# A change to a kernel

A Trainium2 kernel in raw Bass. Each change is traced through the code before it is run; then its result is given, and at the end why.

## The inputs

From the reference program:

~~~python
D_MODEL = 1024
BATCH = 1
SEQ = 512
DEPTH = 2
HEAD_DIM = 64
N_TOK_HEADS = 12
N_KV_HEADS = 3
GQA_GROUP = N_TOK_HEADS // N_KV_HEADS
N_MEM_HEADS = 4
N_MEM = 256
Q_W = N_TOK_HEADS * HEAD_DIM
KV_W = N_KV_HEADS * HEAD_DIM
QM_W = N_MEM_HEADS * HEAD_DIM
IN_W = Q_W + 2 * KV_W + QM_W
MIX_WIDTH = Q_W + QM_W
D_FF = -(-8 * D_MODEL // (3 * 256)) * 256
N_MIXERS = 3
BLOCK = 128
A_RADIUS = 128
C_GROUPS = ((128, 1), (512, 4), (2048, 16))
ROPE_THETA = 500000.0
ROPE_DIMS = HEAD_DIM // 4
AXIAL_THETA = 10000.0
GRID_W = 64
EPS = 1e-6
N_A = (DEPTH + 2) // N_MIXERS
N_B = (DEPTH + 1) // N_MIXERS
ATTN_SCALE = HEAD_DIM ** -0.5
DEPTH_2 = 1
RW_HEADS = 8
RW_HEAD_DIM = 64
RW_DIM = RW_HEADS * RW_HEAD_DIM
W_LORA = 64
A_LORA = 64
G_LORA = 128
GN_EPS = 64e-5
MLA_HEADS = 8
QK_NOPE = 64
QK_ROPE = 32
V_HEAD = 64
Q_LORA = 384
KV_LORA = 256
ROPE_THETA_2 = 10000.0
Q_BLOCK = 128
N_GROUPS = 4
EXPERTS_PER_GROUP = 8
N_EXPERTS = N_GROUPS * EXPERTS_PER_GROUP
TOP_K = 2
D_EXPERT = 256
def setup_inputs(seed=0):
    out = dict(first_inputs(seed))
    for name, value in second_inputs(seed + 1).items():
        if name != "x":
            out[name + "_2"] = value
    return out
def setup_inputs(seed=0):
    import zlib
    import numpy as np
    out = dict(_drawn_inputs(seed))
    spreads = {}
    factors = {'mem_norm_g': 2.865,
     'attn_sink': 8.0,
     'qk_norm_g': 7.762,
     'g_ffn_post': 2.87,
     'mix_norm_g_2': 5.446,
     'rw_w_up_2': 27.824,
     'rw_a0_2': 5.454,
     'rw_k_k_2': 24.824,
     'rw_k_a_2': 3.383,
     'rw_gn_w_2': 46.59,
     'rw_gn_b_2': 55.077,
     'mla_g_qa_2': 8.0,
     'mla_g_kva_2': 7.623,
     'ffn_norm_g_2': 14.521,
     'moe_b_group_2': 38.606,
     'moe_b_router_2': 44.701,
     'final_norm_g_2': 7.788}
    for name, (base, spread) in spreads.items():
        noise = np.random.default_rng([zlib.crc32(name.encode()), seed]).standard_normal(out[name].shape)
        drawn = base * np.exp(spread * noise) if base else spread * noise
        out[name] = __import__('jax').numpy.asarray(drawn.astype(out[name].dtype))
    for name, factor in factors.items():
        out[name] = (out[name] * factor).astype(out[name].dtype)
    return out
~~~

## The kernel

This version passes the check below. Parts that the changes do not touch are left out, as marked.

~~~python
from contextlib import ExitStack, nullcontext
import numpy as np
import concourse.bass as bass
from concourse import mybir
F32 = mybir.dt.float32
I32 = mybir.dt.int32
F32R = mybir.dt.float32r
U32 = mybir.dt.uint32
ALU = mybir.AluOpType
ACT = mybir.ActivationFunctionType
AX = mybir.AxisListType.X
P = 128
NT = 4
S = 512
D = 1024
NB = 24
# ... lines 17 to 21 left out
CONST = {}
def const_table():
    parts, at = [], [0]
# ... lines 25 to 49 left out
    up = lambda n: (sc // (2 * n) == tc // (2 * n)) & (sc % (2 * n) < n) & (tc % (2 * n) >= n)
# ... lines 51 to 85 left out
    last = None
class Mark:
    counting = True
    def __init__(self, sem, by, step=1):
        self.sem, self.by, self.step, self.n, self.at = sem, by, step, 0, {}
    def up(self, *name):
        self.n += self.step
        self.at[name] = self.n
        self.by.last = (self.sem, self.n)
        return self.sem, self.step
    def __getitem__(self, name):
        name = name if isinstance(name, tuple) else (name,)
        return self.sem, (self.at.get(name, self.step) if Mark.counting else self.at[name])
def build(nc, I, out, hn_scr, y_scr, x_scr, consts):
    with ExitStack() as ctx:
        marks = []
        def mark(name, by, step=1):
            marks.append(Mark(ctx.enter_context(nc.semaphore(name)), by, step))
            return marks[-1]
        pe, vec, act, pool, queue = [Order() for _ in range(5)]
        AR_N = 53200
        arena_at = -(-nc.sbuf_base // 32) * 32
        arena = ctx.enter_context(nc.sbuf_tensor("arena", [P, AR_N], F32))
        ps = [ctx.enter_context(nc.psum_tensor(f"ps{i}", [P, 512], F32))[:, :] for i in range(8)]
        def place(name, col, n, dt=F32):
            assert 0 <= col and col + n <= AR_N, (name, col, n)
            if dt == F32:
                return arena[:, col:col + n]
            return nc.alloc_sbuf_tensor_at(name, [P, n], dt, offset=arena_at + 4 * col)[:, :]
# ... lines 115 to 120 left out
        X = i4(Xf)
# ... lines 122 to 125 left out
        C = place("C", top, NCONST)
        k_ = lambda n: C[:, CONST[n][0]:CONST[n][1]]
        ident = k_("ident")
# ... lines 129 to 138 left out
        def small(n):
            stp[0] += n
            assert stp[0] <= 900
            return st[:, stp[0] - n:stp[0]]
        U0 = -(-(st0 + 900) // 8) * 8
# ... lines 144 to 157 left out
        def at(name, col, n):
            assert col + n <= 27648, name
            return place(name, U0 + col, n)
# ... lines 161 to 169 left out
        def bank(e, key, by, step, of=allb):
            b = of.ids[of.n % len(of.ids)]
            of.n += 1
            if freed[b] is not None:
                e.wait_ge(*freed[b][0][freed[b][1]])
            freed[b] = (by, step)
            key = key if isinstance(key, tuple) else (key,)
            assert key not in seat or not Mark.counting, key
            seat[key] = b
            return ps[b]
        held = lambda *key: ps[seat.get(key, 0) if Mark.counting else seat[key]]
        def mm(e, o, l, r, start, stop):
            return e.matmul(o, l, r, start=start, stop=stop, skip_group_check=True)
# ... lines 183 to 278 left out
        def a_norm_tile(e, tag, i):
            src, nt, D_, scr, g, dst = NORMS[tag]
            e.activation(scr(i), src(i), ACT.Square, scale=float(D_ ** -0.5), accum_out=NS[tag][0][:, i:i + 1]).then_inc(
# ... lines 282 to 325 left out
        def a_split(e, hi, view, *name):
            e.wait_ge(*v_half[name])
            e.activation(view(hi[1]), view(hi[0]), ACT.Copy).then_inc(*a_half.up(*name))
# ... lines 329 to 356 left out
        def a_mkv_bank(e, l, i):
            e.wait_ge(*p_mkv["mkv", l, i])
            bk = held("mkv", l, i)
            e.activation(KM[:, i, :], bk[:, 0:256], ACT.Copy).then_inc(*a_mkv.up("km", l, i))
            e.activation(VM[:, i, :], bk[:, 256:512], ACT.Copy).then_inc(*a_mkv.up("vm", l, i))
# ... lines 362 to 380 left out
        def a_mkv_turn(e, l, i, hp):
            e.wait_ge(*p_mkv["kms", l, i, hp])
            e.activation(KMS[:, :, 2 * hp:2 * hp + 2, i * P:(i + 1) * P], held("kms", l, i, hp).rearrange(
                "p (v h q) -> p v h q", v=2, h=2), ACT.Copy).then_inc(*a_mkv.up("kms", l, i, hp))
# ... lines 385 to 547 left out
        def a_qkv_bank(e, l, i, c):
            c0, n = CHUNKS[c]
            e.wait_ge(*p_qkv["qkv", l, i, c])
            e.activation(QKV[:, i, c0:c0 + n], held("qkv", l, i, c)[:, 0:n], ACT.Copy).then_inc(*a_qkv.up("out", l, i, c))
# ... lines 552 to 576 left out
        def v_head_norm(e, i):
# ... lines 578 to 586 left out
            e.tensor_scalar(ms, ms, 1 / 64.0, eps6, ALU.mult, ALU.add).then_inc(*v_qkv.up("mean", i))
# ... lines 588 to 603 left out
        def a_head_root(e, i):
            ms = TM[:, 0:15]
            e.wait_ge(*v_qkv["mean", i])
# ... lines 607 to 701 left out
        def a_divisors(e, u, last):
# ... lines 703 to 705 left out
            e.activation(RDEN, held("r", u["name"])[:, 0:256], ACT.Copy).then_inc(*a_att.up("r", u["name"]))
        def turned(u, k):
            return p_att[("turned", u["name"]) if k == u["n"] // P - 1 else ("t", u["name"], k)]
        def a_turns(e, u, old):
            if old:
                e.wait_ge(*p_att["pv", old])
            for k in range(u["n"] // P):
                if not on_vec(k):
                    e.wait_ge(*turned(u, k))
                    e.activation(u["pt"][:, k, :], held("t", u["name"], k), ACT.Copy).then_inc(*a_att.up("pt", u["name"], k))
# ... lines 716 to 781 left out
        def a_prepare(e, l, g, i):
# ... lines 783 to 786 left out
            e.activation(QST[:, gb, :, i * P:(i + 1) * P], held("q", l, g, i).rearrange("p (h q) -> p h q", h=4),
                         ACT.Copy).then_inc(*a_att.up("q", l, g, i))
            if g < 3:
                e.wait_ge(*p_att["k", l, g, i])
                e.activation(KST[:, gb, :, i * P:(i + 1) * P], held("k", l, g, i)[:, 0:256].rearrange(
                    "p (v q) -> p v q", v=2), ACT.Copy).then_inc(*a_att.up("k", l, g, i))
# ... lines 793 to 897 left out
        def v_post_step(e, tag, i, mean_beside=lambda: None, square_beside=lambda: None):
# ... lines 899 to 907 left out
            if i < NT:
                e.wait_ge(*g_pow[(*tag, i)])
                e.scalar_tensor_tensor(X[:, i], z["o"](i), RS[:, c], X[:, i], ALU.mult, ALU.add).then_inc(
# ... lines 911 to 915 left out
            if i < NT:
# ... lines 917 to 922 left out
                e.tensor_scalar(z["scr"](i), X[:, i], RS2[:, c], None, ALU.mult).then_inc(*v_post.up(*tag, "normed", i))
# ... lines 924 to 936 left out
        def a_post_step(e, tag, i):
            z = POST[tag]
            if i < NT:
                e.wait_ge(*v_post[(*tag, "sum", i)])
                e.wait_ge(*act.last)
                e.activation(z["junk"](i), X[:, i], ACT.Square, scale=1 / 32.0, accum_out=MS2[:, i:i + 1]).then_inc(
                    *a_post.up(*tag, "x", i))
            if i and z["split"]:
                hi = z["split"][0]
                for x in ((), (), (), range(NT))[i - 1] if tag == ("dn", 1) else (i - 1,):
                    e.wait_ge(*v_half[(*tag, x)])
                    e.activation(tile_of(x)(hi[1]), tile_of(x)(hi[0]), ACT.Copy).then_inc(*a_half.up(*tag, x))
# ... lines 949 to 1016 left out
        def a_o_high(e, l, i):
            e.wait_ge(*v_half["O", l, i])
            e.activation(tile_of(i)(T16r), tile_of(i)(T16f), ACT.Copy).then_inc(*a_half.up("O", l, i))
        def a_wo(e, l):
# ... lines 1021 to 1024 left out
            for k in range(4):
                e.wait_ge(*v_half["W", l, k])
                e.activation(WOH[l][k][1], WOH[l][k][0], ACT.Copy).then_inc(*a_half.up("W", l, k))
# ... lines 1028 to 1045 left out
        DN_K = [(0, 8), (8, 16), (16, 22)]
# ... lines 1047 to 1102 left out
        def p_down(e, l):
            tag = ("dn", l)
            def part(n, i, ks):
                q, h = n // 2, n % 2
                wv, ts = halves(DNJ(l, n)), slice(i * P, (i + 1) * P)
                for k in ks:
                    k_ = k - DN_K[q][0]
# ... lines 1110 to 1267 left out
        def a_columns(e):
            first = a_rows(e, 0)
            seen = 0
            for s4, (c0, nc_) in enumerate(ZC):
                for q in range(nc_):
# ... lines 1273 to 1281 left out
                    e.activation(ZI[:, c % 2, 1:513], held("z", c), ACT.Copy).then_inc(*a_z.up("zi", c))
# ... lines 1283 to 1340 left out
        def p_rows(e, j):
# ... lines 1342 to 1360 left out
            mm(e, bk, k_("bones"), T1, True, True).then_inc(*p_rw.up("bon", j))
            yield from (12, 13)
        def a_rows(e, j):
# ... lines 1364 to 1371 left out
            e.activation(T5, k0_, ACT.Copy, scale=gcol("rw_k_k_2")[:, js]).then_inc(*a_rw.up("kk1", j))
# ... lines 1373 to 1379 left out
            e.activation(T3, T1, ACT.Exp, scale=-1.0).then_inc(*a_rw.up("down", j))
# ... lines 1381 to 1387 left out
            e.wait_ge(*v_rw["at", j])
# ... lines 1389 to 1391 left out
        def v_rows(e, j):
# ... lines 1393 to 1399 left out
            e.tensor_tensor_scan(T1, k_("keep"), T0, 0.0, ALU.mult, ALU.add).then_inc(*v_rw.up("scan", j))
# ... lines 1401 to 1418 left out
            e.scalar_tensor_tensor(ARt[:, :, 0:128], v4(T0), -1.0, v4(T5), ALU.mult, ALU.mult).then_inc(*v_rw.up("at", j))
# ... lines 1420 to 1439 left out
        def p_group_norm(e, j):
            e.wait_ge(*v_rw["y", j, 1])
            bk = bank(e, ("mean", j), v_rw, ("yc", j), sideb)
            mm(e, bk, k_("bmean"), y_, True, True).then_inc(*p_rw.up("mean", j))
# ... lines 1444 to 1465 left out
        def v_group_norm(e, j):
            BON = SETS[j % 2][3]
            yield 1
            e.wait_ge(*p_rw["mean", j])
            e.tensor_tensor(yc, y_, held("mean", j), ALU.subtract).then_inc(*v_rw.up("yc", j))
# ... lines 1471 to 1527 left out
        def a_front(e, j):
# ... lines 1529 to 1531 left out
            for x, dst in enumerate((VT[j % 2], Kt, Bt)):
                e.wait_ge(*p_rw["T", j, x])
                e.activation(dst, v4(held("T", j, x)), ACT.Copy).then_inc(*a_rw.up("T", j, x))
# ... lines 1535 to 1537 left out
            e.activation(AU.rearrange("p (h m) n -> p m h n", h=2)[:, :, :, 0:64], halves_of(held("T", j, 3)), ACT.Copy).then_inc(
# ... lines 1539 to 1541 left out
            e.activation(AU[:, :, 64:128], i8(held("us", j)), ACT.Copy).then_inc(*a_rw.up("us", j))
            yield
        def v_front(e, j):
# ... lines 1545 to 1547 left out
            for mp in range(2):
                e.wait_ge(*p_rw["gm", j, mp])
                for hh in range(2):
                    e.tensor_tensor(GM[:, 4 * hh + 2 * mp:4 * hh + 2 * mp + 2, :],
                                    held("gm", j, mp, hh).rearrange("p (i n) -> p i n", i=2),
                                    k_("mgram").unsqueeze(1).broadcast_to((P, 2, 256)), ALU.mult).then_inc(
# ... lines 1554 to 1558 left out
            for hh in range(2):
                e.tensor_tensor(XX[:, 4 * hh:4 * hh + 4, 0:64], held("low", j, hh)[:, 0:256].rearrange("p (m n) -> p m n", m=4),
                                k_("low1").unsqueeze(1).broadcast_to((P, 4, 64)), ALU.mult).then_inc(*v_rw.up("low", j, hh))
            e.wait_ge(*v_rw["gm", j, 1, 1])
            e.tensor_tensor(XX[:, :, 64:128], GM[:, :, 0:64], k_("up1").unsqueeze(1).broadcast_to((P, 8, 64)), ALU.mult).then_inc(
# ... lines 1564 to 1566 left out
            e.tensor_tensor(XX.rearrange("p i (x n) -> p i x n", x=2), XX.rearrange("p i (x n) -> p i x n", x=2),
                            k_("ident64").unsqueeze(1).unsqueeze(1).broadcast_to((P, 8, 2, 64)), ALU.add).then_inc(
# ... lines 1569 to 1648 left out
        def a_middle(e, j):
            for lv in range(5):
                for q in range(2):
                    e.wait_ge(*p_rw["t1", j, lv, q])
                    e.activation(T1b[:, 4 * q:4 * q + 4, :], held("t1", j, lv, q)[:, 0:256].rearrange("p (i n) -> p i n", i=4),
                                 ACT.Copy).then_inc(*a_rw.up("t1", j, lv, q))
# ... lines 1655 to 1657 left out
            for q in range(2):
                e.wait_ge(*p_rw["pp", j, q])
                e.activation(PP[:, 4 * q:4 * q + 4, :], v4(held("pp", j, q)), ACT.Copy).then_inc(*a_rw.up("pp", j, q))
# ... lines 1661 to 1782 left out
        p_la, v_la, a_la = mark("la_bank", pe), mark("la_step", vec), mark("la_moved", act)
        KF = at("KF", 3200, 3072).rearrange("p (i h d) -> p i h d", i=4, h=8)
        YMT = k3(at("YMT", 6272, 2048))
        QS = at("QS", 8832, 3072).rearrange("p (i h d) -> p i h d", i=4, h=8)
        QTh, KTh = [at(n, c, 2048).rearrange("p (h t) -> p h t", h=4) for n, c in (("QTh", 11904), ("KTh", 13952))]
        VV = at("VV", 22016, 2048).rearrange("p (i h d) -> p i h d", i=4, h=8)
        TMP = at("TMP", 26112, 512)
        GX = both("GX", 0, 4096)
        YR = Z[:, 0:4, :]
        posf = small(4)
# ... lines 1793 to 1795 left out
        def v_angles(e):
# ... lines 1797 to 1806 left out
            e.tensor_tensor(a3(ang), posf.unsqueeze(2).broadcast_to((P, 4, 16)), k_("invf").unsqueeze(1).broadcast_to((P, 4, 16)),
# ... lines 1808 to 1810 left out
            e.tensor_scalar(nn, ang, float(1 / (2 * np.pi)), None, ALU.mult).then_inc(*mk)
# ... lines 1812 to 1819 left out
            c2 = float(np.float32(np.round((2 * np.pi - c1) * 2 ** 20) / 2 ** 20))
            c3 = float(2 * np.pi - c1 - c2)
# ... lines 1822 to 1836 left out
            e.tensor_scalar(nn, nn, -1.0, float(np.pi / 2), ALU.mult, ALU.add).then_inc(*mk)
# ... lines 1838 to 1890 left out
        def a_latent(e, other):
# ... lines 1892 to 1894 left out
            for name, dst, n in (("cq", CQ, 384), ("ck", CK, 288)):
                for i in range(NT):
                    if i % 2 == 0:
                        e.wait_ge(*p_la[name, i])
                        e.activation(dst[:, i, :], held(name, i)[:, 0:n], ACT.Copy).then_inc(*a_la.up(name, i))
# ... lines 1900 to 1907 left out
            for i in range(NT):
                e.wait_ge(*p_la["qu", i, 0])
                e.activation(QS[:, i, 0:4, :], held("qu", i, 0)[:, 0:384].rearrange("p (h d) -> p h d", h=4),
                             ACT.Copy).then_inc(*a_la.up("qu", i, 0))
            for i in range(NT):
                for h in range(2):
                    e.wait_ge(*p_la["kv", i, h])
                    b4 = held("kv", i, h).rearrange("p (h d) -> p h d", h=4)
                    e.activation(KF[:, i, 4 * h:4 * h + 4, 0:64], b4[:, :, 0:64], ACT.Copy).then_inc(*a_la.up("k", i, h))
                    e.activation(VV[:, i, 4 * h:4 * h + 4, :], b4[:, :, 64:128], ACT.Copy).then_inc(*a_la.up("v", i, h))
            for q in range(4):
                a_split(e, GX, chunk(1024 * q), "gx", q)
            for g in range(2):
                for s, dst in ((0, QTh), (1, KTh)):
                    for h in (0, 2):
                        e.wait_ge(*p_la["hT", g, s, h])
                        e.activation(dst[0:96, h, :], held("hT", g, s, h)[0:96, :], ACT.Copy).then_inc(
# ... lines 1925 to 1968 left out
        p_ga, v_ga, a_ga = mark("branch_bank", pe), mark("branch_step", vec), mark("branch_tanh", act)
        SG = at("SG", 12928, 2048).rearrange("p (b t) -> p b t", b=4)
        MH, ML = both("MH", U0 + 2048, 4096), both("ML", U0 + 8832, 4096)
        MT = k3(ML[0])
        HN = [at("HN0", 25600, 1024), PB2, at("HN2", 24576, 1024), at("HN3", 12928, 1024)]
        ms_n, rs_n = small(4), small(4)
        YLO = (both("YRL", U0, 2048), both("YML", U0 + 6272, 2048))
        YHI = [[both(f"YH{br}{k}", c, 512) for k, c in enumerate(cs)] for br, cs in enumerate((
            (U0 + 26624, U0 + 27136, U0 + 27648, U0 + 8320), (U0 + 26112, U0 + 24576, U0 + 25088, U0 + 25600)))]
# ... lines 1978 to 2075 left out
        p_ou, v_ou, a_ou = mark("out_bank", pe), mark("out_step", vec), mark("out_squared", act)
# ... lines 2077 to 2112 left out
        def v_out_stage(e):
# ... lines 2114 to 2116 left out
            for h in range(2):
                if h == 0:
                    v_take(e, OUTJ(1), 4096)
                for i in range(NT):
                    xs = X[:, i, 512 * h:512 * h + 512]
                    e.wait_ge(*p_ou["ou", h, i])
                    e.tensor_tensor(xs, xs, held("ou", h, i), ALU.add).then_inc(*v_ou.up("x", h, i))
                    if h:
# ... lines 2125 to 2128 left out
                        e.tensor_scalar(ms_n[:, c], ms_n[:, c], eps6, None, ALU.add).then_inc(*v_ou.up("mean", i))
                        e.wait_ge(*g_pow["hn", i])
                        e.tensor_scalar(HN[i], X[:, i], rs_n[:, c], None, ALU.mult).then_inc(*v_ou.up("hn", i))
# ... lines 2132 to 2136 left out
        def a_out_stage(e):
            a_take(e, OUTJ(1), 4096)
            for i in range(NT):
                e.wait_ge(*v_ou["x", 1, i])
                e.activation(HN[i], X[:, i], ACT.Square, scale=1 / 32.0, accum_out=ms_n[:, i:i + 1]).then_inc(*a_ou.up("sq", i))
# ... lines 2142 to 2147 left out
        p_ro, v_ro, a_ro = mark("router_bank", pe), mark("router_step", vec), mark("router_exp", act)
        RB = [at("RB0", 13952, 1408), at("RB1", 10368, 2560)]
# ... lines 2150 to 2159 left out
        TQ, POS = rbuf(1, 256, 2, 4), rbuf(1, 128, 4)
        CNT, XN, XEND, XSTA = [rbuf(1, 32) for _ in range(4)]
        OHP, OHB = at("OHP", 12928, 1024).rearrange("p (q i n) -> p q i n", q=2, i=4), rbuf(1, 192, 2, 4)
        C7, X7, XB = rbuf(1, 224), rbuf(1, 56).rearrange("p (j n) -> p j n", n=7), rbuf(1, 512)
        PS2, SQ2, G2, ISX, XB2, HX, HM, CM, CX, PRT, SLT = [rbuf(1, 8) for _ in range(11)]
        assert rp[0] <= 1408 and rp[1] <= 2560
        q4 = lambda ap: ap.rearrange("p (q i) -> p q i", q=2)
        ng, sg, gg, e2, w1, w2, dn = [small(4) for _ in range(7)]
# ... lines 2168 to 2173 stand in the diff
            e.wait_ge(*v_ou["h", i, 1])
            for k in range(8):
                t = mm(e, bk[:, 0:36], HT[:, k, i * P:(i + 1) * P], rw[:, k, :], k == 0, k == 7)
            t.then_inc(*p_ro.up("lg", i))
        def v_choose(e, i):
            def go(*name):
                e.wait_ge(*vec.last)
                return v_ro.up(*name)
            i4_, i32_ = k_("iota")[:, 0:4], k_("iota")[:, 0:32]
# ... lines 2183 to 2196 left out
            e.tensor_scalar(OG[:, i, :], i4_, F8[:, i, 0:1], None, ALU.is_equal).then_inc(*m)
            m = go()
            e.tensor_scalar(OM[:, i, :], OG[:, i, :], 1.0, -NEG, ALU.subtract, ALU.mult).then_inc(*m)
            e.tensor_tensor(g8(FMk[:, i, :]), g8(LG[:, i, :]), OG[:, i, :].unsqueeze(2).broadcast_to((P, 4, 8)),
                            ALU.mult).then_inc(*v_ro.up("own", i))
# ... lines 2202 to 2211 left out
            for q in range(2):
                e.tensor_scalar(OH[:, q, i, :], i32_, K2[:, 4 * q + i:4 * q + i + 1], None, ALU.is_equal).then_inc(
# ... lines 2214 to 2216 left out
        def p_router(e):
# ... lines 2218 to 2220 left out
            e.matmul(bk[:, 0:P], k_("triu"), MM_, start=True, stop=False, skip_group_check=True)
            for n in range(1, NT + 1):
                t = e.matmul(bk[:, 32 * n:160], k_("ones"), MM_[:, 0:NT + 1 - n, :], start=False, stop=n == NT,
# ... lines 2224 to 2235 left out
        def v_numbers(e, part, c0, n, read):
# ... lines 2237 to 2241 left out
            e.scalar_tensor_tensor(YPL[:, cs], k_("iota")[:, cs], 128.0, YPL[:, cs], ALU.mult, ALU.add).then_inc(
                *v_ro.up("y_block", c0))
            e.wait_ge(*vec.last)
            e.tensor_scalar(YIX[:, cs].bitcast(U32), YPL[:, cs], k_("tokid")[:, 0:1], 1024.0, ALU.add, ALU.add).then_inc(
# ... lines 2246 to 2253 left out
        def v_router(e):
# ... lines 2255 to 2265 left out
            def one_hot(part, q, c0, n, block):
                m = go("block", part, q)
                e.tensor_tensor(OHB[:, q, :, c0:c0 + n], k_("iota")[:, c0:c0 + n].unsqueeze(1).broadcast_to((P, NT, n)),
                                of(block, q, n), ALU.is_equal).then_inc(*m)
                m = go("ohb", part, q)
                e.tensor_tensor(OHB[:, q, :, c0:c0 + n], OHB[:, q, :, c0:c0 + n],
                                k_("tokid").unsqueeze(2).broadcast_to((P, NT, n)), ALU.mult).then_inc(*m)
            def one_hot_place(part, q, place_):
                e.tensor_tensor(OHP[:, q], k_("iota").unsqueeze(1).broadcast_to((P, NT, P)), of(place_, q, P),
                                ALU.is_equal).then_inc(*v_ro.up("ohp", part, q))
# ... lines 2276 to 2295 left out
            seven = k_("iota")[:, 1:8]
# ... lines 2297 to 2302 left out
            e.tensor_tensor_scan(XEND, k_("ones")[:, 0:32], XN, 0.0, ALU.mult, ALU.add).then_inc(*m)
# ... lines 2304 to 2313 left out
            e.tensor_tensor(PRT, PS2, G2, ALU.subtract).then_inc(*v_ro.up("within"))
# ... lines 2315 to 2319 left out
            e.scalar_tensor_tensor(CX, HX, -8.0, XB2, ALU.mult, ALU.add).then_inc(*m)
            e.tensor_tensor(HX, HX, HM, ALU.subtract).then_inc(*v_ro.up("hd"))
            m = go()
            e.scalar_tensor_tensor(CX, CX, 16.0, CM, ALU.add, ALU.subtract).then_inc(*m)
            e.tensor_tensor(HX, HX, ISX, ALU.mult).then_inc(*v_ro.up("hi"))
            m = go()
            e.tensor_tensor(CX, CX, ISX, ALU.mult).then_inc(*m)
            e.tensor_tensor(PRT, PRT, HX, ALU.add).then_inc(*v_ro.up("p1"))
            m = go()
            e.tensor_tensor(CX, CX, CM, ALU.add).then_inc(*m)
            e.tensor_tensor(PRT, PRT, HM, ALU.add).then_inc(*v_ro.up("p2"))
            m = go("place")
            e.tensor_scalar(PRT, PRT, 64.0, None, ALU.mult).then_inc(*m)
            for q in range(2):
                one_hot("more", q, 16, 8, CX)
            e.wait_ge(*p_ro["idx"])
            for q in range(2):
                one_hot_place("more", q, PRT)
        def v_router_end(e):
            def go(*name):
# ... lines 2340 to 2354 stand in the diff
            e.reciprocal(gg, sg).then_inc(*v_ro.up("gg"))
            e.wait_ge(*a_ro["e2"])
            e.tensor_scalar(w1, e2, 1.0, None, ALU.add).then_inc(*v_ro.up("w1"))
            m = go()
            e.reciprocal(w1, w1).then_inc(*m)
            m = go()
# ... lines 2361 to 2374 stand in the diff
        XG = [at("XG0", 25600, 1024), PB2]
        YB = [place("YB0", top + P + 2048, 1024), at("YB1", 24576, 1024)]
        XTm = [place(f"XTm{q}", top + P + 1024 * q, 1024).rearrange("p (k t) -> p k t", k=8) for q in range(2)]
# ... lines 2378 to 2383 stand in the diff
        def expert_weights(e, w, n, x):
            if n < 16:
                return w[expert_of(n, x)].rearrange("(p k) n -> p k n", p=P)
            j = n - 16 + 8 * x
            r = e.value_load(ebi[0:1, j:j + 1].bitcast(I32), min_val=0, max_val=31)
            return w[bass.ds(r, 1), :, :].rearrange("o (p k) n -> p (o k) n", p=P)
        def s_gate_up(e, u):
            if u >= RING:
                e.wait_ge(*p_mo["up", (u - RING) // 2])
            if u // 2 == LAST:
                s_gate_up_half(e, u, 0, d_gu[u % RING].up(u))
                return
            e.dma_start(WGU[u % RING].rearrange("p (k n) -> p k n", k=8), expert_weights(e, Wgu, u // 2, u % 2)).then_inc(
                *d_gu[u % RING].up(u))
        def s_gate_up_half(e, u, h, raised):
            ks = slice(4 * h, 4 * h + 4)
            e.dma_start(WGU[u % RING].rearrange("p (k n) -> p k n", k=8)[:, ks],
                        expert_weights(e, Wgu, u // 2, u % 2)[:, ks]).then_inc(*raised)
        def s_down(e, u):
            if u >= RING:
                e.wait_ge(*p_mo["down", (u - RING) // 2])
            e.dma_start(WDN[u % RING].rearrange("p (k n) -> p k n", k=2), expert_weights(e, Wdn, u // 2, u % 2)).then_inc(
                *d_dn[u % RING].up(u))
        def s_first_experts(e):
# ... lines 2408 to 2411 left out
            s_down(e, 0)
            s_down(e, 1)
# ... lines 2414 to 2417 left out
            s_down(e, 2)
            for u in (3, 4):
                s_gate_up(e, u)
                s_down(e, u)
# ... lines 2422 to 2425 left out
            e.wait_ge(*p_ro["more"])
            s_down(e, 5)
        def s_experts(e, n):
            for m in [n + 1] if n not in (15, NB - 1) else []:
                for u in (2 * m, 2 * m + 1):
                    if u >= RING:
                        s_gate_up(e, u)
# ... lines 2433 to 2440 stand in the diff
                for u in (32, 33):
                    s_gate_up(e, u)
            s_experts(e, n)
        def g_rows(e, n):
            if n >= 2:
                e.wait_ge(*p_mo["xT", n - 2, 1])
            if n == 16:
# ... lines 2448 to 2450 left out
        def p_expert_x(e, n):
            xg = XG[n % 2]
            for hf in range(2):
                bk = bank(e, ("xT", n, hf), v_mo, ("xT", n, hf))
# ... lines 2455 to 2457 left out
                t.then_inc(*p_mo.up("xT", n, hf))
        def v_expert_x(e, n):
            for hf in range(2):
                e.wait_ge(*p_mo["xT", n, hf])
                e.tensor_tensor(XTm[n % 2][:, 4 * hf:4 * hf + 4, :], k4(held("xT", n, hf)),
                                fg[:, 4 * hf:4 * hf + 4].unsqueeze(2).broadcast_to((P, 4, P)), ALU.mult).then_inc(
                    *v_mo.up("xT", n, hf))
# ... lines 2465 to 2473 stand in the diff
                e.wait_ge(*d_gu[u % RING][u])
            e.wait_ge(*v_mo["xT", n, 1])
            for k in range(8):
                for x in range(2):
                    if n == LAST and k == 4:
                        e.wait_ge(*d_half[x]["in"])
                    t = mm(e, bk[HALF[x], :], XTm[n % 2][:, k, HALF[x]], w[x][:, k, :], k == 0, k == 7)
            t.then_inc(*p_mo.up("up", n))
        def a_expert_up(e, n):
            e.wait_ge(*p_mo["up", n])
# ... lines 2484 to 2489 stand in the diff
            e.scalar_tensor_tensor(th, th, 1.0, bk[:, 0:256], ALU.add, ALU.mult).then_inc(*v_mo.up("silu", n))
            e.wait_ge(*vec.last)
            e.scalar_tensor_tensor(a, th, 0.5, bk[:, 256:512], ALU.mult, ALU.mult).then_inc(*v_mo.up("a", n))
        def p_expert_down(e, n):
            a, aT = ACTB[n % 2], AT_[n % 2]
            bk = bank(e, ("aT", n), a_mo, ("aT", n))
            e.wait_ge(*v_mo["a", n])
            for k in range(2):
                t = tr(e, bk[:, k * P:(k + 1) * P], a.rearrange("p (q k) -> p k q", k=2)[:, k, :])
            t.then_inc(*p_mo.up("aT", n))
            w = [WDN[(2 * n + x) % RING].rearrange("p (k n) -> p k n", k=2) for x in range(2)]
# ... lines 2501 to 2507 stand in the diff
                        t = mm(e, bk[HALF[x], :], aT[:, k, HALF[x]], w[x][:, k, 512 * h:512 * h + 512], k == 0, k == 1)
                t.then_inc(*p_mo.up(*(("down", n) if h else ("y", n))))
        def a_expert_down(e, n):
# ... lines 2511 to 2529 stand in the diff
            for n in range(n0, n1):
                expert and expert(e, n)
            for n in range(n0, min(n0 + 4, n1)):
                rows and rows(e, n)
            x and x(e, n0)
# ... lines 2535 to 2547 stand in the diff
                m.at["first",] = m.n
            e.wait_ge(*v_ro["eb"])
            e.wait_ge(*d_fill["all"])
            count = e.value_load(ebi[0:1, NX:NX + 1].bitcast(I32), min_val=0, max_val=NX)
            with e.If(count < 1):
                for m in ends:
                    e.wait_ge(m.sem, m.n)
                for m in own:
                    e.wait_ge(*m["first"])
                    e.sem_inc(m.sem, m.at.get(("last",), 0) - m.at["first",])
            with e.If(count > 0):
                blocks(e, 16, NB, **parts)
                for m in ends:
# ... lines 2561 to 2590 stand in the diff
                e.wait_ge(*a_fin["sq", i])
                e.tensor_scalar(ms_f[:, c], ms_f[:, c], eps6, None, ALU.add).then_inc(*v_fin.up("mean", i))
            def last(i):
# ... lines 2594 to 2615 stand in the diff
            last(2)
# ... lines 2617 to 2623 stand in the diff
            for i in range(NT):
                g_root(e, ms_f[:, i:i + 1], rs_f[:, i:i + 1], v_fin["mean", i], "final", i)
        def sync(e):
            for i in range(NT):
                e.dma_start(X[:, i], I["x"][0, i * P:(i + 1) * P, :]).then_inc(*d_x[i].up("all"))
            e.dma_start(C[:, 0:P], consts[:, 0:P]).then_inc(*d_first.up("ident"))
            rows, r0 = [], 0
            for name, l, n in GROWS:
# ... lines 2632 to 2660 left out
            for j in range(WOJ(0, 0), len(jobs)):
# ... lines 2662 to 2671 left out
                if j == ZJ[0] + 1:
                    e.wait_ge(*v_post["dn", 1, "sum", 3])
                    e.dma_start(x_scr.rearrange("(i p) d -> p i d", p=P), X).then_inc(*d_xio.up("out"))
            e.wait_ge(*p_ga["ga", 3, 1, 1])
            e.wait_ge(*d_xio["out"])
            e.dma_start(X, x_scr.rearrange("(i p) d -> p i d", p=P)).then_inc(*d_xio.up("in"))
# ... lines 2678 to 2680 left out
            for i in range(NT):
                e.wait_ge(*v_fin["out", i])
                e.dma_start(out_v[:, i, :], X[:, i, :]).then_inc(*d_out[i].up("all"))
            for i in range(NT):
                e.wait_ge(*d_out[i]["all"])
        def tensor(e):
# ... lines 2687 to 2703 left out
            experts(e, (p_mo,), x=p_expert_x, up=p_expert_up, down=p_expert_down)
            p_final(e)
        def vector(e):
# ... lines 2707 to 2724 left out
            experts(e, (v_mo,), x=v_expert_x, up=v_expert_up, down=v_expert_down)
            v_final(e)
        def scalar(e):
# ... lines 2728 to 2748 left out
            experts(e, (a_mo,), up=a_expert_up, down=a_expert_down)
            a_final(e)
        def gpsimd(e):
# ... lines 2752 to 2765 left out
            for i in range(NT):
                g_root(e, ms_n[:, i:i + 1], rs_n[:, i:i + 1], v_ou["mean", i], "hn", i)
# ... lines 2768 to 2770 left out
            experts(e, (), d_y, rows=g_rows, down=g_expert_out)
# ... lines 2772 to 2799 left out
def kernel(**inputs):
# ... lines 2801 to 2813 left out
    y_scr = nc.dram_tensor("y_scr", (NB * P, D), F32).ap()
# ... lines 2815 to 2818 left out
~~~

## The check

Each version is built for the chip and then run in the instruction-level simulator with its race detector on. The run must end, and the outputs must be finite and agree with the reference within bounds. A version can fail by a data race, a semaphore race, a deadlock, NaN or inf, wrong values, a read of memory that it has not written, or a refusal by the build. The simulator fills memory that was never written with NaN and refuses most reads of bytes that still belong to an earlier tile.

## Change 1, to the kernel above

~~~diff
--- before.py
+++ after.py
@@ -2168,6 +2168,7 @@
         slotu = small(8)
         IDX, YPL, YIX = small(24), small(24), small(24)
         PLM, PAST = small(8), small(8)
+        FL, PL, WM = small(8), small(8), small(8)
         ebf, ebi = small(16), small(24)
         def p_logits(e, i):
             bk = bank(e, ("lg", i), v_ro, ("lg", i))
@@ -2340,15 +2341,19 @@
                 e.wait_ge(*vec.last)
                 return v_ro.up(*name)
             e.scalar_tensor_tensor(SLT, CX, 128.0, PRT, ALU.mult, ALU.add).then_inc(*v_ro.up("place_row"))
+            e.tensor_scalar(FL, CX, float(LAST), None, ALU.is_equal).then_inc(*v_ro.up("in_last"))
+            e.tensor_copy(NUM, k_("iota")).then_inc(*v_ro.up("numbers"))
             XB3 = XB[0:1, :].rearrange("p (b n) -> p b n", b=NX)
             e.tensor_tensor(XB3, XEND[0:1, :].unsqueeze(1).broadcast_to((1, NX, 32)),
                             k_("iota")[0:1, 0:NX].unsqueeze(2).broadcast_to((1, NX, 32)), ALU.is_le).then_inc(*v_ro.up("xb"))
             m = go()
             e.tensor_copy(slotu.bitcast(U32), SLT).then_inc(*m)
             e.tensor_reduce(ebf[0:1, 0:NX], XB3, AX, ALU.add).then_inc(*v_ro.up("xe"))
+            e.tensor_scalar(PL, FL, -65536.0, 65536.0, ALU.mult, ALU.add).then_inc(*v_ro.up("not_in_last"))
             m = go()
             e.tensor_scalar(ebf[0:1, 0:NX], ebf[0:1, 0:NX], 31.0, None, ALU.min).then_inc(*m)
             e.tensor_copy(ebi[0:1, NX:NX + 1].bitcast(I32), XEND[0:1, 31:32]).then_inc(*v_ro.up("count"))
+            e.tensor_tensor(PL, PL, PRT, ALU.add).then_inc(*v_ro.up("place_in_last"))
             m = go("eb")
             e.tensor_copy(ebi[0:1, 0:NX].bitcast(I32), ebf[0:1, 0:NX]).then_inc(*m)
             e.wait_ge(*a_ro["eg", 3])
@@ -2361,14 +2366,18 @@
             e.tensor_tensor(w1, w1, gg, ALU.mult).then_inc(*m)
             m = go("w")
             e.tensor_tensor(w2, w1, e2, ALU.mult).then_inc(*m)
+            e.wait_ge(*vec.last)
+            for q, w in enumerate((w1, w2)):
+                e.scalar_tensor_tensor(WM[:, 4 * q:4 * q + 4], FL[:, 4 * q:4 * q + 4], 1.0, w, ALU.is_lt, ALU.mult).then_inc(
+                    *v_ro.up("w_but_last", q))
+        p_fin, v_fin, a_fin = mark("final_bank", pe), mark("final_step", vec), mark("final_squared", act)
         p_mo, v_mo, a_mo = mark("moe_bank", pe), mark("moe_step", vec), mark("moe_moved", act)
-        RING = 6
+        RING, LAST = 6, 15
         d_gu = [mark(f"gate_up{i}_in", queue, 16) for i in range(RING)]
         d_dn = [mark(f"down{i}_in", queue, 16) for i in range(RING)]
         d_gat = [mark(f"rows{i}_in", queue, 16) for i in range(2)]
         d_y = [mark(f"block{i}_out", queue, 16) for i in range(2)]
         d_half = [mark(f"gate_up{i}_second_in", queue, 16) for i in range(2)]
-        LAST = 15
         WGU = [place("GU0", 16384, 4096), place("GU1", 8192, 4096), at("GU2", 20480, 4096),
                at("GU3", 15360, 4096), place("GU4", 12288, 4096), HTf]
         WDN = [at(f"DN{x}", c, 2048) for x, c in enumerate((0, 6272, 2048, 4096, 8320, 10368))]
@@ -2378,6 +2387,11 @@
         assert CONST["ident"] == (0, P) and P + 3072 <= NCONST
         ACTB, THm = [[at(f"{n}{q}", c + 256 * q, 256) for q in range(2)] for n, c in (("ACTB", 12928), ("THm", 13952))]
         AT_ = [at(f"AT{q}", 13440 + 256 * q, 256).rearrange("p (k t) -> p k t", k=2) for q in range(2)]
+        YL = [place("YL0", U0 + 27648, 512), at("YL1", 14464, 512)]
+        NUM = at("NUM", 15232, P)
+        OHL = [ap.rearrange("p (i n) -> p i n", i=4) for ap in YL]
+        WL = [place(f"WLB{q}", U0 + c, 256).rearrange("p (i t) -> p i t", i=2) for q, c in enumerate((28160, 14976))]
+        y_two_before = lambda n: 13 if n == 17 else n - 2
         Wgu, Wdn = I["moe_w_gu_2"][0], I["moe_w_down_2"][0]
         HALF = (slice(0, 64), slice(64, 128))
         expert_of = lambda n, x: n + 16 * x
@@ -2433,8 +2447,11 @@
                 if m == LAST:
                     for x in range(2):
                         s_gate_up_half(e, 2 * m + x, 1, d_half[x].up("in"))
-            for u in (2 * n, 2 * n + 1):
+            for u in (2 * n, 2 * n + 1) if n != LAST - 1 else ():
                 if u >= RING:
+                    s_down(e, u)
+            if n == LAST - 2:
+                for u in (2 * n + 2, 2 * n + 3):
                     s_down(e, u)
         def s_more_experts(e, n):
             if n == 16:
@@ -2465,9 +2482,31 @@
             if n == 0:
                 v_router_end(e)
                 v_numbers(e, "more", 16, 8, "more_unused")
+            if n == 4:
+                v_last_places(e)
+        def v_last_places(e):
+            e.wait_ge(*v_ro["w_but_last", 1])
+            for q, w in enumerate((w1, w2)):
+                for i in range(NT):
+                    e.tensor_scalar(OHL[q][:, i], NUM, PL[:, 4 * q + i:4 * q + i + 1], w[:, i:i + 1], ALU.is_equal,
+                                    ALU.mult).then_inc(*v_fin.up("own", q, i))
+        def p_last_places(e):
+            bk = bank(e, ("places",), a_fin, ("places", 1))
+            e.wait_ge(*v_fin["own", 1, 3])
+            for i in range(NT):
+                for q in range(2):
+                    t = mm(e, bk[:, i * P:(i + 1) * P], OHL[q][:, i], ident, q == 0, q == 1)
+            t.then_inc(*p_fin.up("places"))
+        def a_last_places(e):
+            e.wait_ge(*p_fin["places"])
+            for q in range(2):
+                e.activation(WL[q], held("places")[:, 256 * q:256 * q + 256].rearrange("p (i t) -> p i t", i=2),
+                             ACT.Copy).then_inc(*a_fin.up("places", q))
         def p_expert_up(e, n):
             if n == 0:
                 p_places(e, "more", 16, 8, "more_unused")
+            if n == 6:
+                p_last_places(e)
             bk = bank(e, ("up", n), v_mo, ("a", n))
             w = [WGU[(2 * n + x) % RING].rearrange("p (k n) -> p k n", k=8) for x in range(2)]
             for u in (2 * n, 2 * n + 1):
@@ -2484,6 +2523,8 @@
             if n == 0:
                 e.wait_ge(*a_ro["e2"])
             e.activation(THm[n % 2], held("up", n)[:, 0:256], ACT.Tanh, scale=0.5).then_inc(*a_mo.up("tanh", n))
+            if n == 6:
+                a_last_places(e)
         def v_expert_up(e, n):
             th, a, bk = THm[n % 2], ACTB[n % 2], held("up", n)
             e.wait_ge(*a_mo["tanh", n])
@@ -2501,7 +2542,7 @@
             for u in (2 * n, 2 * n + 1):
                 e.wait_ge(*d_dn[u % RING][u])
             for h in range(2):
-                bk = bank(e, ("y", n, h), *((v_mo if h else a_mo), ("y", n, h)))
+                bk = bank(e, ("y", n, h), *((v_mo if h and n != LAST else a_mo), ("y", n, h)))
                 e.wait_ge(*a_mo["aT", n])
                 for k in range(2):
                     for x in range(2):
@@ -2511,19 +2552,29 @@
             e.wait_ge(*p_mo["aT", n])
             e.activation(AT_[n % 2], held("aT", n)[:, 0:256].rearrange("p (k t) -> p k t", k=2), ACT.Copy).then_inc(
                 *a_mo.up("aT", n))
+            if n == LAST:
+                e.wait_ge(*p_mo["y", n])
+                e.activation(YL[0], held("y", n, 0), ACT.Copy).then_inc(*a_mo.up("y", n, 0))
+                e.wait_ge(*p_mo["down", n])
+                e.activation(YL[1], held("y", n, 1), ACT.Copy).then_inc(*a_mo.up("y", n, 1))
+                return
             if n >= 2:
-                e.wait_ge(*d_y[n % 2][n - 2])
+                e.wait_ge(*d_y[n % 2][y_two_before(n)])
             e.wait_ge(*p_mo["y", n])
             e.activation(YB[n % 2][:, 0:512], held("y", n, 0), ACT.Copy).then_inc(*a_mo.up("y", n, 0))
         def g_expert_out(e, n):
+            if n == LAST:
+                return
             e.wait_ge(*v_ro["y_place", 0 if n < 16 else 16])
             e.wait_ge(*a_mo["y", n, 0])
             e.wait_ge(*v_mo["y", n, 1])
             e.indirect_dma_start(y_scr, bass.IndirectOffsetOnAxis(ap=YIX[:, n:n + 1].bitcast(U32), axis=0), YB[n % 2], None,
                                  bounds_check=NB * P - 1, oob_is_err=False).then_inc(*d_y[n % 2].up(n))
         def v_expert_down(e, n):
+            if n == LAST:
+                return
             if n >= 2:
-                e.wait_ge(*d_y[n % 2][n - 2])
+                e.wait_ge(*d_y[n % 2][y_two_before(n)])
             e.wait_ge(*p_mo["down", n])
             e.tensor_copy(YB[n % 2][:, 512:1024], held("y", n, 1)).then_inc(*v_mo.up("y", n, 1))
         def blocks(e, n0, n1, x=None, up=None, down=None, rows=None, expert=None):
@@ -2535,13 +2586,16 @@
             up and up(e, n0)
             x and x(e, n0 + 1)
             for n in range(n0, n1):
+                if n == LAST - 1:
+                    down and down(e, n)
                 if n + 1 < n1:
                     up and up(e, n + 1)
                 if n + 2 < n1:
                     x and x(e, n + 2)
                 if rows and n + 4 < n1:
                     rows(e, n + 4)
-                down and down(e, n)
+                if n != LAST - 1:
+                    down and down(e, n)
         def experts(e, own, ends=(), **parts):
             blocks(e, 0, 16, **parts)
             for m in own:
@@ -2561,30 +2615,23 @@
                     e.wait_ge(m.sem, m.n)
             for m in own:
                 m.at["last",] = m.n
-        p_fin, v_fin, a_fin = mark("final_bank", pe), mark("final_step", vec), mark("final_squared", act)
         d_back = [mark(f"back{x}_in", queue, 16) for x in range(8)]
         d_out = [mark(f"out{i}", queue, 16) for i in range(NT)]
-        YG = [place(f"YG{q}", 8192 + 1024 * q, 1024) for q in range(8)]
+        YG = [at(f"YG{q}", (20480, 15360)[q // 4] + 1024 * (q % 4), 1024) for q in range(8)]
         out_v = out[0].rearrange("(i p) d -> p i d", p=P)
         ms_f, rs_f = small(4), small(4)
         def g_back(e):
-            e.wait_ge(*p_mo["down", NB - 1])
             for i in range(NT):
                 for q in range(2):
                     e.indirect_dma_start(YG[2 * i + q], None, y_scr, bass.IndirectOffsetOnAxis(
                         ap=slotu[:, 4 * q + i:4 * q + i + 1].bitcast(U32), axis=0)).then_inc(*d_back[2 * i + q].up("in"))
-        DW = [place(f"DW{i}", 16384 + P * i, P) for i in range(NT)]
         def p_final(e):
+            e.wait_ge(*a_fin["places", 1])
             for i in range(NT):
                 for h in range(2):
-                    bk = bank(e, ("fin", h, i), v_fin, ("y2", h, i))
-                    mm(e, bk, ident, X[:, i, 512 * h:512 * h + 512], True, False)
-            for i in range(NT):
-                e.wait_ge(*v_fin["diag", i])
-                e.wait_ge(*d_back[2 * i]["in"])
-                for h in range(2):
-                    mm(e, held("fin", h, i), DW[i], YG[2 * i][:, 512 * h:512 * h + 512], False, True).then_inc(
-                        *p_fin.up("y1", h, i))
+                    bk = bank(e, ("fin", h, i), v_fin, ("y3", h, i))
+                    e.wait_ge(*a_mo["y", LAST, h])
+                    mm(e, bk, WL[i // 2][:, i % 2], YL[h], True, True).then_inc(*p_fin.up("y3", h, i))
         def v_final(e):
             def mean(i):
                 c = slice(i, i + 1)
@@ -2594,22 +2641,24 @@
                 e.wait_ge(*g_pow["final", i])
                 e.scalar_tensor_tensor(X[:, i], X[:, i], rs_f[:, i:i + 1], ROW, ALU.mult, ALU.mult).then_inc(
                     *v_fin.up("out", i))
-            e.wait_ge(*p_mo["up", NB - 1])
-            for i in range(NT):
-                e.tensor_scalar(DW[i], ident, w1[:, i:i + 1], None, ALU.mult).then_inc(*v_fin.up("diag", i))
+            for i in range(NT):
+                for q in range(2):
+                    e.wait_ge(*d_back[2 * i + q]["in"])
+                    if q:
+                        e.wait_ge(*v_fin["y1", i])
+                    e.scalar_tensor_tensor(X[:, i], YG[2 * i + q], WM[:, 4 * q + i:4 * q + i + 1], X[:, i], ALU.mult,
+                                           ALU.add).then_inc(*v_fin.up(("y1", "y2")[q], i))
             e.wait_ge(*d_row["final"])
             for i in range(NT):
-                if i:
-                    if i >= 2:
-                        mean(i - 2)
-                        if i == 3:
-                            last(0)
-                e.wait_ge(*d_back[2 * i + 1]["in"])
+                if i >= 2:
+                    mean(i - 2)
+                    if i == 3:
+                        last(0)
+                e.wait_ge(*v_fin["y2", i])
                 for h in range(2):
                     c = slice(512 * h, 512 * h + 512)
-                    e.wait_ge(*p_fin["y1", h, i])
-                    e.scalar_tensor_tensor(X[:, i, c], YG[2 * i + 1][:, c], w2[:, i:i + 1], held("fin", h, i), ALU.mult,
-                                           ALU.add).then_inc(*v_fin.up("y2", h, i))
+                    e.wait_ge(*p_fin["y3", h, i])
+                    e.tensor_tensor(X[:, i, c], X[:, i, c], held("fin", h, i), ALU.add).then_inc(*v_fin.up("y3", h, i))
             mean(2)
             last(1)
             mean(3)
@@ -2617,7 +2666,7 @@
             last(3)
         def a_final(e):
             for i in range(NT):
-                e.wait_ge(*v_fin["y2", 1, i])
+                e.wait_ge(*v_fin["y3", 1, i])
                 e.activation(YG[2 * i + 1], X[:, i], ACT.Square, scale=1 / 32.0, accum_out=ms_f[:, i:i + 1]).then_inc(
                     *a_fin.up("sq", i))
         def g_final(e):
~~~

### Trace

1. The hunks in order.
- Smalls FL, PL and WM, 24 columns in all.
- v_router_end: FL, NUM, PL and WM, with new v_ro names.
- Marks p_fin/v_fin/a_fin and LAST move up.
- New places YL/OHL, NUM and WL, and `y_two_before`.
- Sync: the down weights for u=28,29 are issued one block earlier.
- New v/p/a_last_places at n=4, 6 and 6.
- Block 15: ScalarE copies both y halves to YL, with no scatter and no VectorE copy.
- blocks(): down(14) runs before up(15).
- Tail: YG moves to U0+20480 and U0+15360, DW goes, the first expert sums run on VectorE, and block 15 is added by matmul.

2. FL, PL, WM. FL reads CX just as SLT does one line earlier. "not_in_last" reads FL after a `go()` that waited for "xb", which is later than "in_last". "place_in_last" follows the next `go()`, which waits for "not_in_last". The value is PRT when CX==15, else 65536+PRT, which no column number 0..127 equals. WM waits on `vec.last`, i.e. w2; `FL < 1` times w gives w outside block 15 and 0 inside. The instructions take SBUF fp32 operands, which is legal.

3. NUM. XTm0 covers top+128..top+1152 and is written at n=0 before v_router_end; XTm1 and YB0 come later. Does iota survive until NUM copies it? The old code reads iota[0:NX] there and v_numbers reads iota[16:24] afterwards. Columns up to 127 depend on the left-out constant layout. The copy runs before x(1), so XTm1 cannot precede it.

4. Columns from U0: ACTB 12928-13440, AT 13440-13952, THm 13952-14464, YL1 14464-14976, WLB1 14976-15232, NUM 15232-15360, GU3 from 15360. These are disjoint. RB0 spans 13952-15360 and so aliases YL1, WLB1 and NUM. OHL1 is written at n=4, after the router weights, so the `a_ro` reads and writes are past. NUM is written before the wait on a_ro["eg",3]; whether a live router tile sits in RB0's last 128 columns is left out. YL0 and WLB0 use 27648-28416, and place() asserts the arena end. YH02 at 27648 belongs to an earlier stage, long finished.

5. The transposed weights. VectorE does own(q,i) inside x(4), after waiting for w_but_last 1. PE waits for own(1,3) at up(6). Each 128-column group in the bank is start (q=0) then stop (q=1), closed before the next start. The later start clears bits, not data, as the Trainium skill's PSUM page says, so finished groups keep their sums. The result is [place, token]. ScalarE waits for p_fin places and copies 256 columns twice. The names match: ("places",) and ("places",1). x(4) precedes up(6) in every blocks() order, so there is no cycle. OHL is overwritten by YL only at block 15, on ScalarE, which has waited for the PE reads.

6. Ring and order. s_experts(13) issues down loads 26,27 and then 28,29; 28,29 wait for p_mo down 11. n=14 issues none, and n=15 issues 30,31, which wait for down 12. Gate loads 30,31 at n=14 wait for up 12. PE runs down(14), then up(15), then down(15), and ScalarE, VectorE and Pool share that order. Each wait is on an earlier item, so no ring of waits forms.

7. d_y[1] has names 1,3,..,13,17,19,21,23; n=17 waits for 13 and n=16 for 14, both present. No user of v_mo["y",15,1] remains, because Pool returns first and the bank of ("y",15,1) is now released by a_mo.

8. YG over GU2/GU3. The wait p_mo["down", NB-1] is gone. Does anything order gathers after the last weight reads? Pool's experts() has ends d_y. When blocks 16-23 are skipped, the last user of GU2/GU3 is n=13 (u=26,27), and d_y[1] for 13 implies its up matmuls. u=32,33 are loaded only by s_more_experts. With count above 0, u=44,45 (n=22) are last, and d_y[0] for 22 follows y(22). The d_y waits also order the y_scr writes before the gathers. GU0/GU1, used by block 15, are no longer touched, which closes this.

9. Tail. `wait_ge(*d_back[...]["in"])` precedes each VectorE read of YG, and y1 is waited for before y2. X was last written by VectorE in the out stage, and its Square reader was waited for through the mean. PE waits for a_fin places 1 and a_mo y(15,h), giving WL.T @ YL with K = 128 places, N = 512 and one full bank per tile. VectorE waits for y2 and y3, while ScalarE's junk write into YG[2i+1] waits for y3(1,i). The removed v wait on up(NB-1) protected DW at GU0, which no longer exists.

10. Gathered rows of block 15. slotu still points to y_scr rows 1920..2047 for tokens placed there, and the printed code no longer scatters them. WM is 0 for these, but 0 times NaN is NaN. Is there another writer? `e.wait_ge(*d_fill["all"])` shows a completed fill ahead of the tail on every engine, Pool included; its target is in left-out lines. Unused y_scr rows already went unwritten by the bounded scatter and skipped blocks 16-23 write nothing, so a fill of y_scr is a plausible reading, but the printed lines do not prove it.

11. Unused places in YL. WL has zero rows there, and YL must be finite. XG is transposed by PE for whole blocks, as in the kernel above that passes, so stale rows are likely finite.

12. Weighing. Ordering, slot reuse, names, shapes and arithmetic hold. The riskiest new access is the gather of unscattered block 15 rows times zero, which would give NaN if d_fill did not cover them. Second is NUM over the end of RB0. Neither is shown to fail, and the line nearest to closing the first is the d_fill wait. The forecast is a pass, with NaN as the main alternative.

Verdict before the run: it passes the check (chance of passing: 60 in 100).

### Result

The version passed the check. It also gave the right result on a Trainium2 chip.

## Why change 1 passed

A near version failed with a data race:

~~~text
RaceCondition: Single-core race (core 0)
WRITE(arena) without proper synchronization with prior op READ(arena) which is DVE instruction #1933, but this WRITE is only synchronized with DVE instructions through #1920.
[cut]
~~~

From that version to this one:

~~~diff
--- before.py
+++ after.py
@@ -2343,4 +2343,5 @@
             e.scalar_tensor_tensor(SLT, CX, 128.0, PRT, ALU.mult, ALU.add).then_inc(*v_ro.up("place_row"))
             e.tensor_scalar(FL, CX, float(LAST), None, ALU.is_equal).then_inc(*v_ro.up("in_last"))
+            e.tensor_copy(NUM, k_("iota")).then_inc(*v_ro.up("numbers"))
             XB3 = XB[0:1, :].rearrange("p (b n) -> p b n", b=NX)
             e.tensor_tensor(XB3, XEND[0:1, :].unsqueeze(1).broadcast_to((1, NX, 32)),
@@ -2388,4 +2389,5 @@
         AT_ = [at(f"AT{q}", 13440 + 256 * q, 256).rearrange("p (k t) -> p k t", k=2) for q in range(2)]
         YL = [place("YL0", U0 + 27648, 512), at("YL1", 14464, 512)]
+        NUM = at("NUM", 15232, P)
         OHL = [ap.rearrange("p (i n) -> p i n", i=4) for ap in YL]
         WL = [place(f"WLB{q}", U0 + c, 256).rearrange("p (i t) -> p i t", i=2) for q, c in enumerate((28160, 14976))]
@@ -2487,5 +2489,5 @@
             for q, w in enumerate((w1, w2)):
                 for i in range(NT):
-                    e.tensor_scalar(OHL[q][:, i], k_("iota"), PL[:, 4 * q + i:4 * q + i + 1], w[:, i:i + 1], ALU.is_equal,
+                    e.tensor_scalar(OHL[q][:, i], NUM, PL[:, 4 * q + i:4 * q + i + 1], w[:, i:i + 1], ALU.is_equal,
                                     ALU.mult).then_inc(*v_fin.up("own", q, i))
         def p_last_places(e):
~~~

The one-hot for block 15 needs column numbers in `v_last_places`, run inside x(4). By then the constant table is being reused: `XTm` and `YB0` cover `top + P` up to `top + P + 3072`. The near version read `k_("iota")` there. Its message reports an arena write ordered only after DVE #1920, while DVE #1933 still reads.

The writer is not named. Likely it is ScalarE's copy into `YB[0][:, 0:512]` at n=2. VectorE runs x(4) before down(2), and nothing in ScalarE's down(2) waits for the `own` instructions. Reuse began earlier still, so those reads could also have seen overwritten numbers (not run separately).

This version copies the table with `e.tensor_copy(NUM, k_("iota"))` in `v_router_end`, inside x(0). VectorE reaches x(1) later. ScalarE's first `YB0` write waits for `p_mo["y", 0]`, and PE's down(0) waits for `v_mo["a", 0]`, which VectorE raises after the copy and its `vec.last` waits. `NUM` at 15232 to 15360 touches neither `WLB1` nor `GU3`.

The rule comes from the code and the message: a late reader of a reused region must be ordered before the first overwrite, or read a copy made before it.

The trace in hindsight. The forecast was right. Step 3 decided it, placing the `NUM` copy before x(1) and naming the `XTm` and `YB0` overlay. It asserted that `YB0` comes later without quoting the chain through `v_mo["a", 0]`, and it did not ask what reading `iota` at n=4 would do. Steps 3, 4 and 10 rested on left-out lines: the constant layout, the router tiles at the end of `RB0`, and the target of `d_fill`. Step 11 inferred finite rows. The simulator pass and the correct chip result settle, for these inputs, that the gathered block 15 rows times zero gave no NaN and that `NUM` over `RB0` did no damage.

To carry over. When a change adds a late read of a constant whose columns are reused by other tiles, list every later writer on every engine, and check that the read, or a copy of the constant, is ordered before the first of them.
